# A change to a kernel

A Trainium2 kernel in Tile. Each change is traced through the code before it is run; then its result is given, and at the end why.

## The inputs

From the reference program:

~~~python
D_MODEL = 1024
BATCH = 1
SEQ = 1024
DEPTH = 1
ML_H = 4
ML_HD = D_MODEL // 8
ML_W = ML_H * ML_HD
ML_CONV = 4
ML_CHUNK = 64
ATT_H = 8
ATT_KV = 2
ATT_HD = 64
ATT_W = ATT_H * ATT_HD
WINDOW = 128
ATT_BLOCK = WINDOW
ROPE_THETA = 10000.0
MIX_W = ML_W + ATT_W
IN_COLS = 4 * ML_W + 2 * ML_H + ATT_W + 2 * ATT_KV * ATT_HD
D_FF = 2816
FFN_CONV = 3
N_MOD = 6
RMS_EPS = 1e-6
kernel_name = "hybrid_mlstm_swa_convffn_layer"
_drawn_inputs = setup_inputs
def setup_inputs(seed: int = 0) -> dict:
    key = jax.random.key(seed)
    ks = jax.random.split(key, 24)
    f32 = jnp.float32
    nrm = lambda k, shp, s: jax.random.normal(k, shp, f32) * s
    gain = lambda k, shp: 1.0 + 0.05 * jax.random.normal(k, shp, f32)
    L = DEPTH
    f_bias = jnp.linspace(3.0, 6.0, ML_H, dtype=f32)[None, :] + nrm(ks[7], (L, ML_H), 0.1)
    return {
        "x": nrm(ks[0], (BATCH, SEQ, D_MODEL), 1.0),
        "c": nrm(ks[1], (BATCH, D_MODEL), 1.0),
        "w_ada": nrm(ks[2], (L, D_MODEL, N_MOD * D_MODEL), 0.5 * D_MODEL ** -0.5),
        "b_ada": nrm(ks[3], (L, N_MOD * D_MODEL), 0.02),
        "pre_mix_g": gain(ks[4], (L, D_MODEL)),
        "w_in": nrm(ks[5], (L, D_MODEL, IN_COLS), D_MODEL ** -0.5),
        "ml_conv_w": nrm(ks[6], (L, ML_CONV, 2 * ML_W), ML_CONV ** -0.5),
        "ml_conv_b": nrm(ks[8], (L, 2 * ML_W), 0.02),
        "ml_i_b": nrm(ks[9], (L, ML_H), 0.1),
        "ml_f_b": f_bias,
        "ml_norm_g": gain(ks[10], (L, ML_H, ML_HD)),
        "attn_sinks": nrm(ks[11], (L, ATT_H), 1.0),
        "attn_norm_g": gain(ks[12], (L, ATT_W)),
        "w_out": nrm(ks[13], (L, MIX_W, D_MODEL), MIX_W ** -0.5),
        "post_mix_g": gain(ks[14], (L, D_MODEL)),
        "pre_ffn_g": gain(ks[15], (L, D_MODEL)),
        "w_up": nrm(ks[16], (L, D_MODEL, 2 * D_FF), D_MODEL ** -0.5),
        "ffn_conv_w": nrm(ks[17], (L, FFN_CONV, 2 * D_FF), FFN_CONV ** -0.5),
        "ffn_conv_b": nrm(ks[18], (L, 2 * D_FF), 0.02),
        "w_down": nrm(ks[19], (L, D_FF, D_MODEL), D_FF ** -0.5),
        "post_ffn_g": gain(ks[20], (L, D_MODEL)),
    }
def setup_inputs(seed=0):
    import zlib
    import numpy as np
    out = dict(_drawn_inputs(seed))
    spreads = {}
    factors = {'pre_mix_g': 3.941,
     'ml_conv_b': 64.0,
     'ml_i_b': 200.0,
     'ml_norm_g': 7.908,
     'attn_sinks': 22.9,
     'attn_norm_g': 4.366,
     'post_mix_g': 4.058,
     'pre_ffn_g': 2.942,
     'ffn_conv_b': 7.449,
     'post_ffn_g': 4.208}
    for name, (base, spread) in spreads.items():
        noise = np.random.default_rng([zlib.crc32(name.encode()), seed]).standard_normal(out[name].shape)
        drawn = base * np.exp(spread * noise) if base else spread * noise
        out[name] = __import__('jax').numpy.asarray(drawn.astype(out[name].dtype))
    for name, factor in factors.items():
        out[name] = (out[name] * factor).astype(out[name].dtype)
    return out
~~~

## The kernel

This version passes the check below. Parts that the changes do not touch are left out, as marked.

~~~python
import math
from contextlib import ExitStack
import numpy as np
import concourse.bass as bass
import concourse.tile as tile
from concourse import mybir
from concourse._compat import with_exitstack
F32 = mybir.dt.float32
F32R = mybir.dt.float32r
AF = mybir.ActivationFunctionType
ALU = mybir.AluOpType
AX = mybir.AxisListType
PSUM = bass.MemoryType.PSUM
DRAM = bass.MemoryType.DRAM
P = 128
D = 1024
S = 1024
NB = S // P
KD = D // P
ML_H = 4
HD = 128
# ... lines 22 to 25 left out
NEG = -1e30
C_BADA = 0
C_PREMIX = C_BADA + 48
C_PREFFN = C_PREMIX + 8
# ... lines 30 to 36 left out
NCOL = C_FCB + 2 * NFF
# ... lines 38 to 42 left out
VW = HD + 2
ATT0 = ML_H * VW
MIXC = ATT0 + 512
@with_exitstack
def layer_kernel(
    ctx: ExitStack,
    tc: tile.TileContext,
# ... lines 50 to 55 stand in the diff
    w_up: bass.AP,
    w_down: bass.AP,
    cols: bass.AP,
    rows: bass.AP,
    consts: bass.AP,
    out: bass.AP,
    dbg=None,
):
    nc = tc.nc
    V, A, G, T = nc.vector, nc.scalar, nc.gpsimd, nc.tensor
    def f(ap):
        return ap.bitcast(F32)
    def bc(ap, axis, shape):
        return ap.unsqueeze(axis).to_broadcast(shape)
    def split(hi, lo, src, eng=V):
        return A.copy(hi, src), eng.tensor_tensor(lo, src, f(hi), op=ALU.subtract)
    def mm3(ps, lh, ll, rh, rl, first, last):
        T.matmul(ps, lh, rh, start=first, stop=False)
        T.matmul(ps, lh, rl, start=False, stop=False)
        return T.matmul(ps, ll, rh, start=False, stop=last)
    def rstd_of(dst, ssq, n):
        G.tensor_scalar(dst, ssq, 1.0 / n, EPS, op0=ALU.mult, op1=ALU.add)
        G.tensor_tensor(dst, dst, neghalf[:, : dst.shape[1]], op=ALU.pow)
    cp = ctx.enter_context(tc.tile_pool(name="const", bufs=1))
    drp = ctx.enter_context(tc.tile_pool(name="scratch", bufs=1, space=DRAM))
    ident = cp.tile([P, P], F32, name="ident")
    cv = cp.tile([P, NCOL], F32, name="cv")
    rw = cp.tile([P, 16], F32, name="rw")
    ones = cp.tile([P, P], F32, name="ones")
    neghalf = cp.tile([P, 8], F32, name="neghalf")
    mod = cp.tile([P, 48], F32, name="mod")
    gains = cp.tile([P, 4, 8], F32, name="gains")
# ... lines 88 to 94 stand in the diff
    wp = ctx.enter_context(tc.tile_pool(name="w", bufs=1))
    px = ctx.enter_context(tc.tile_pool(name="psum_x", bufs=1, space=PSUM))
    adap = tc.alloc_tile_pool(name="ada", bufs=1, side="right")
    py = tc.alloc_tile_pool(name="psum_y", bufs=1, space=PSUM)
    mm = lambda name: px.tile([P, 512], F32, tag="mm", bufs=2, name=name)
    pB = lambda name: px.tile([P, 512], F32, tag="B", bufs=2, name=name)
    pA = lambda name: py.tile([P, 512], F32, tag="A", bufs=2, name=name)
# ... lines 102 to 104 left out
    def transposed_pair(i, name):
        return tuple(hp.tile([P, KD, 512], F32R, tag=f"{part}{i}", name=f"{name}{part}{i}") for part in ("hi", "lo"))
# ... lines 107 to 110 left out
    def w_unit(src, w, name, engs=(V,), dst=None):
        raw = w_raw(f"{name}raw")
        nc.sync.dma_start(raw[:, :w], src)
        hi, lo = (dst or w_pair)(name)
        n = w // len(engs)
        for i, eng in enumerate(engs):
            s = slice(i * n, (i + 1) * n)
            split(hi[:, s], lo[:, s], raw[:, s], eng)
        return hi, lo
    cb = adap.tile([P, D], F32, name="cb")
    ubk = adap.tile([P, 4 + S], F32, name="ubk")
    yp = tc.alloc_tile_pool(name="first_qk", bufs=1, side="right")
# ... lines 123 to 128 stand in the diff
        nc.sync.dma_start(w, w_ada[j * P : (j + 1) * P, :])
        return w
    def ada_sum(j, w):
        return V.scalar_tensor_tensor(w, w, 0.5, cb, op0=ALU.mult, op1=ALU.mult, accum_out=mod[:, j : j + 1])
    def behind(dma, mm_):
        tc.add_manual_dep(dma.ins, mm_.ins.name, mybir.DependencyInfo(mybir.DependencyClass.Sync, mybir.DependencyReason.DATA), reason="load in step")
    def order(later, earlier):
        tc.add_manual_dep(later.ins, earlier.ins.name, mybir.DependencyInfo(mybir.DependencyClass.NoSync, mybir.DependencyReason.DATA), reason="order")
    def mod_shift(part, k0, k1):
        s = slice(8 * part + k0, 8 * part + k1)
        V.tensor_tensor(mod[:, s], mod[:, s], cv[:, C_BADA + 8 * part + k0 : C_BADA + 8 * part + k1], op=ALU.add)
    def mod_gain(dst, part, base, k0, k1, plus):
        mod_shift(part, k0, k1)
        V.scalar_tensor_tensor(
            dst[:, k0:k1], mod[:, 8 * part + k0 : 8 * part + k1], plus,
            cv[:, base + k0 : base + k1], op0=ALU.add, op1=ALU.mult,
        )
    units = []
    NU = 22
    def ensure(n):
        while len(units) < min(n, NU):
            u = len(units)
# ... lines 151 to 157 stand in the diff
    ssq = cp.tile([P, NB], F32, name="ssq")
    rst = cp.tile([P, NB], F32, name="rst")
    gb = cp.tile([P, KD], F32, name="gb")
    xs = [block_tile(b, f"x{b}")[:, :D] for b in range(NB)]
    def x_load(b):
        nc.sync.dma_start(xs[b], x[b * P : (b + 1) * P, :])
    def ada_tile(i, j):
        i = i if i < 10 else (i - 10) ^ 1
        if i < 2:
            return ap0.tile([P, D], F32, tag=f"w{i}", name=f"ada{j}")
        return block_tile(i - 2, f"ada{j}")[:, :D]
    adas = {}
    def ada_pair(k, which=(0, 1)):
        for i in which:
            j = (8 + k, k)[i]
            adas[j] = ada_load(j, ada_tile(2 * k + i, j))
    first = []
    def first_load(u, i):
        if len(first) <= u:
            raw = w_raw(f"w{u}raw")
            units.append(w_pair(f"w{u}"))
            first.append((raw, *units[u]))
        c = slice(512 * i, 512 * (i + 1))
        nc.sync.dma_start(first[u][0][:, c], w_in[u][:, c])
    def first_split(u, i):
# ... lines 183 to 188 stand in the diff
        x_load(b)
    nc.sync.dma_start(cv, cols)
    ada_pair(0, (0,))
    x_load(6)
    x_load(7)
    ada_pair(0, (1,))
# ... lines 195 to 200 left out
    nc.sync.dma_start(rw, rows.to_broadcast([P, 16]))
# ... lines 202 to 206 left out
    def x_turn(b):
        V.tensor_scalar(xs[b], xs[b], rst[:, b : b + 1], None, op0=ALU.mult)
        for h in range(2):
            ps = xps[b, h] = (mm, pB)[h](f"xtp{b}")
            for i in range(4):
                T.transpose(ps[:, i * P : (i + 1) * P], xs[b][:, (4 * h + i) * P : (4 * h + i + 1) * P], ident)
    def x_evac(b, h, copy):
        copy(xT[:, 4 * h : 4 * h + 4, b * P : (b + 1) * P], xps[b, h].rearrange("p (a b) -> p a b", a=4))
    def shift_gain(k):
        c = slice(k, k + 1)
        V.tensor_tensor(mod[:, c], mod[:, c], cv[:, C_BADA + k : C_BADA + k + 1], op=ALU.add)
        V.scalar_tensor_tensor(g_mix[:, c], mod[:, 8 + k : 9 + k], cv[:, C_PREMIX + k : C_PREMIX + k + 1], gb[:, c], op0=ALU.mult, op1=ALU.add)
    def h_part(k, t):
        c = slice(k, k + 1)
        hk = xT[:, k, 512 * t : 512 * (t + 1)]
        hi, lo = (part[:, k, :] for part in hT[t])
        return (
            lambda: A.activation(hk, hk, AF.Identity, bias=mod[:, c], scale=g_mix[:, c]),
            lambda: V.tensor_scalar(hk, hk, g_mix[:, c], mod[:, c], op0=ALU.mult, op1=ALU.add),
            lambda: A.copy(hi, hk),
            lambda: V.tensor_tensor(lo, hk, f(hi), op=ALU.subtract),
        )
    C_, D_ = A.copy, V.tensor_copy
# ... lines 230 to 235 stand in the diff
        for i in range(4):
            k = 4 * h + i
            T.matmul(cbs[h][:, i * P : (i + 1) * P], ident[:KD, k : k + 1].to_broadcast([KD, P]), ch8, start=True, stop=True)
    x_turn(0)
    x_square(1)
    x_turn(1)
    x_square(2)
# ... lines 243 to 260 stand in the diff
    w0[0]()
    h0[2]()
    w0[1]()
    h0[3]()
    x_evac(6, 0, C_)
    x_evac(7, 0, D_)
    w1[0]()
# ... lines 268 to 275 stand in the diff
            yield
        shift_gain(k)
    for _ in ada_sums(1):
        pass
    def h_chunk(k):
        if k and k + 3 < KD:
            ada_pair(k + 3)
        sums = ada_sums(k + 2) if k + 2 < KD else iter(())
        if k + 1 < KD:
            for t in range(2):
# ... lines 286 to 288 left out
                next(sums, None)
                rest()
        next(sums, None)
# ... lines 292 to 295 left out
        ensure({1: 3, 3: 4}.get(k, 0))
    ada_left = list(range(16, 48))
    def ada_bg(pool, after=None):
        j = ada_left.pop(0)
        did = ada_sum(j, ada_load(j, pool.tile([P, D], F32, tag="w", bufs=2, name=f"ada{j}")))
        if after is not None:
            order(did, after)
    ends = {}
    def token_group(u, n, evac):
        (h0, l0), (h1, l1) = units[u], units[u + 1]
        uh = [h0[:, : 4 * n].rearrange("p (k n) -> p k n", k=4), h1[:, : 4 * n].rearrange("p (k n) -> p k n", k=4)]
        ul = [l0[:, : 4 * n].rearrange("p (k n) -> p k n", k=4), l1[:, : 4 * n].rearrange("p (k n) -> p k n", k=4)]
        pairs = [(b, h) for p in (0, NB - 2) for h in range(2) for b in (p, p + 1)]
        todo = pairs[:4] + [(b, h) for b in range(2, NB - 2) for h in range(2)] + pairs[4:]
        tiles = {}
        for b, h in todo:
            hi, lo = hT[b // 4]
            ts = slice((b % 4) * P, (b % 4 + 1) * P)
# ... lines 314 to 316 left out
            for k in range(4 * h, 4 * h + 4):
                ends[u, b] = mm3(ps[:, :n], hi[:, k, ts], lo[:, k, ts], uh[h][:, k % 4, :], ul[h][:, k % 4, :], k == 0, k == KD - 1)
            if h:
                evac(b, ps)
    pkv = [p(f"kv{i}") for i in range(2) for p in (pA, pC)]
    pv = [p(f"v{i}") for i in range(2) for p in (mm, pB)]
    def passes(k):
        if k == 0:
            return [(n, b) for t in range(2) for n in range(2) for b in range(4 * t, 4 * t + 4)]
        return [(n, b) for n in ((0, 1) if k < KD - 1 else (1, 0)) for b in range(NB)]
    for k in range(KD):
        h_chunk(k)
        for n, b in passes(k):
                hi, lo = hT[b // 4]
                ts = slice((b % 4) * P, (b % 4 + 1) * P)
                uh, ul = (part[:, (k % 4) * 256 : (k % 4 + 1) * 256] for part in units[2 * (k // 4) + n])
                ps = (pkv, pv)[n][b // 2][:, 256 * (b % 2) : 256 * (b % 2 + 1)]
                mm3(ps, hi[:, k, ts], lo[:, k, ts], uh, ul, k == 0 and b % 2 == 0, k == KD - 1 and b % 2 == 1)
    V.tensor_scalar(nsink, rw[:, 8:16], -1.0, None, op0=ALU.mult)
    front.__exit__(None, None, None)
    ap0.release()
    mix = [block_tile(b, f"mix{b}") for b in range(NB)]
    vscale = 0.25 / math.sqrt(HD)
    def mix_v(b):
        return mix[b][:, :ATT0].rearrange("p (h v) -> p h v", h=ML_H)
    def mix_chunk(b, k):
        return mix_v(b)[:, k, :HD] if k < ML_H else mix[b][:, ATT0 + (k - ML_H) * P : ATT0 + (k - ML_H + 1) * P]
    ap_ = tc.alloc_tile_pool(name="att", bufs=1, side="right")
    khi = ap_.tile([P, S], F32R, name="khi")
    klo = ap_.tile([P, S], F32R, name="klo")
    vat = ap_.tile([P, NB, 2, 65], F32, name="vat")
    G.memset(vat[:, :, :, 64:65], 1.0)
    trig = ap_.tile([P, 2, NB, 32], F32, name="trig")
    nc.scalar.dma_start(trig.rearrange("p t b f -> p (t b f)"), consts[:, K_COS:])
    cos, sin = trig[:, 0], trig[:, 1]
    gates = cp.tile([P, 64], F32, name="gates")
    def rope(dst, src, b, nh):
        cb_ = cos[:, b, :].unsqueeze(1).unsqueeze(1).to_broadcast([P, nh, 2, 32])
        sb_ = sin[:, b, :].unsqueeze(1).to_broadcast([P, nh, 32])
        ta = ap_.tile([P, 256], F32, tag="ra", bufs=2, name=f"ra{b}_{nh}")
        tb = ap_.tile([P, 256], F32, tag="rb", bufs=2, name=f"rb{b}_{nh}")
        ta = ta[:, : nh * 64].rearrange("p (h t f) -> p h t f", h=nh, t=2)
        tb = tb[:, : nh * 64].rearrange("p (h t f) -> p h t f", h=nh, t=2)
        V.tensor_tensor(ta, src, cb_, op=ALU.mult)
        V.tensor_tensor(tb[:, :, 0, :], src[:, :, 1, :], sb_, op=ALU.mult)
# ... lines 362 to 374 stand in the diff
    G.memset(later, 1.0)
    G.affine_select(later, later, pattern=[[1, P]], compare_op=ALU.is_ge, fill=0.0, base=-1, channel_multiplier=-1)
    rsta = cp.tile([P, NB], F32, name="rsta")
    marks = []
    def att_front(gi, b, ps):
        qr = ap_.tile([P, 256], F32, tag="qr", bufs=2, name=f"qr{gi}_{b}")
        rope(qr.rearrange("p (h t f) -> p h t f", h=4, t=2),
             ps[:, :256].rearrange("p (h t f) -> p h t f", h=4, t=2), b, 4)
        pq = pB(f"pq{gi}_{b}")
        for i in range(2):
            T.transpose(pq[:, i * P : (i + 1) * P], qr[:, i * P : (i + 1) * P], ident)
        qhi = ap_.tile([P, 256], F32R, tag="qhi", bufs=2, name=f"qhi{gi}_{b}")
        qlo = ap_.tile([P, 256], F32R, tag="qlo", bufs=2, name=f"qlo{gi}_{b}")
        A.activation(qhi, pq[:, :256], AF.Copy, scale=0.125)
        marks.append(V.scalar_tensor_tensor(qlo, pq[:, :256], 0.125, f(qhi), op0=ALU.mult, op1=ALU.subtract))
        ngm = ap_.tile([P, 4], F32, tag="ngm", bufs=3, name=f"ngm{gi}_{b}")
        mx = ap_.tile([P, 4], F32, tag="mx", bufs=3, name=f"mx{gi}_{b}")
        es = ap_.tile([P, 4], F32, tag="es", bufs=4, name=f"es{gi}_{b}")
        sinks = rw[:, 8:16].rearrange("p (v j) -> p j v", v=2)[:, 2 * gi : 2 * gi + 2, :]
        nsk = nsink.rearrange("p (v j) -> p j v", v=2)[:, 2 * gi : 2 * gi + 2, :]
        sm = ap_.tile([P, 4, P], F32, tag="sm", bufs=4, name=f"sm{gi}_{b}")
        kn = P if b == 0 else 2 * P
        ks = slice((b + 1) * P - kn, (b + 1) * P)
        pss = [pA(f"s{gi}_{b}_{v}")[:, : 2 * kn].rearrange("p (j k) -> p j k", j=2) for v in range(2)]
        for i in range(2):
            for n, (qt, kt) in enumerate(((qhi, khi), (qhi, klo), (qlo, khi))):
                for v in range(2):
                    r = slice(64 * v, 64 * v + 64)
                    T.matmul(pss[v][:, i, :], qt[r, i * P : (i + 1) * P], kt[r, ks], start=n == 0, stop=n == 2)
        smv = sm.rearrange("p (j v) k -> p v j k", v=2)
        for v in range(2):
            si = smv[:, v]
            if b == 0:
                A.copy(si, pss[v])
                G.affine_select(si, si, pattern=[[0, 2], [-1, P]], compare_op=ALU.is_ge, fill=NEG, base=0, channel_multiplier=1)
            else:
                A.copy(si, pss[v][:, :, P:])
                V.copy_predicated(si, bc(later.bitcast(mybir.dt.uint32), 1, [P, 2, P]), pss[v][:, :, :P])
        V.tensor_reduce(mx, sm, axis=AX.X, op=ALU.max)
        V.scalar_tensor_tensor(ngm.rearrange("p (j v) -> p j v", v=2), mx.rearrange("p (j v) -> p j v", v=2), -1.0, nsk, op0=ALU.mult, op1=ALU.min)
        for i in range(4):
            A.activation(sm[:, i, :], sm[:, i, :], AF.Exp, bias=ngm[:, i : i + 1])
        V.tensor_tensor(es.rearrange("p (j v) -> p j v", v=2), ngm.rearrange("p (j v) -> p j v", v=2), sinks, op=ALU.add)
        A.activation(es, es, AF.Exp)
        return sm, es
    def att_back(gi, b, sm, den):
        pt = pB(f"pt{gi}_{b}").rearrange("p (a b) -> p a b", a=4)
        for i in range(4):
            T.transpose(pt[:, i, :], sm[:, i, :], ident)
        pT = ap_.tile([P, 4, P], F32, tag="pT", bufs=4, name=f"pT{gi}_{b}")
        A.copy(pT, pt)
        pTs = [(pT, vat[:, max(b - 1, 0)])]
        if b:
            pN = ap_.tile([P, 4, P], F32, tag="pT", bufs=4, name=f"pN{gi}_{b}")
            G.affine_select(pN, pT, pattern=[[0, 4], [1, P]], compare_op=ALU.is_ge, fill=0.0, base=0, channel_multiplier=-1)
            G.affine_select(pT, pT, pattern=[[0, 4], [-1, P]], compare_op=ALU.is_ge, fill=0.0, base=-1, channel_multiplier=1)
            pTs.insert(0, (pN, vat[:, b]))
        po = pC(f"po{gi}_{b}")[:, :260].rearrange("p (j v d) -> p j v d", j=2, v=2)
        for i in range(4):
            for n, (pt_, va) in enumerate(pTs):
                T.matmul(po[:, i // 2, i % 2, :], pt_[:, i, :], va[:, i % 2, :], start=n == 0, stop=n == len(pTs) - 1)
        V.tensor_tensor(den.rearrange("p (j v) -> p j v", v=2), den.rearrange("p (j v) -> p j v", v=2), po[:, :, :, 64], op=ALU.add)
        V.reciprocal(den, den)
        V.tensor_tensor(
            mix[b][:, ATT0:].rearrange("p (v g j d) -> p g v j d", v=2, g=2, j=2)[:, gi],
            po.rearrange("p j v d -> p v j d")[:, :, :, :64],
            bc(den.rearrange("p (j v) -> p v j", v=2), 3, [P, 2, 2, 64]),
            op=ALU.mult,
        )
        if gi == 1:
            sq = ap_.tile([P, 4, P], F32, tag="sm", bufs=4, name=f"asq{b}")
            A.activation(sq.rearrange("p a b -> p (a b)"), mix[b][:, ATT0:], AF.Square, accum_out=ssq[:, b : b + 1])
            rstd_of(rsta[:, b : b + 1], ssq[:, b : b + 1], 512)
# ... lines 448 to 466 stand in the diff
        def ev(b, ps):
            pending.append((gi, b, *att_front(gi, b, ps)))
            for _ in range(1 + gi):
                ada_bg(ap_, marks[-1])
            if len(pending) > 2:
                att_back(*pending.pop(0))
            if gi == 1 and b == 3:
                rows_.extend(gates_rows())
            if gi == 1 and b == 7:
                gates_columns(*rows_)
# ... lines 477 to 485 stand in the diff
    gi_ = gates[:, 0:32]
    gf_ = gates[:, 32:64]
    tA = cut(0, 32, P)
    tB = cut(32, 32, P)
    tC = cut(64, 32, P)
    V.scalar_tensor_tensor(tA, gf_, -1.0, gf_, op0=ALU.mult, op1=ALU.min)
    A.activation(tA, tA, AF.Exp)
    V.tensor_scalar(tB, tA, 2.0, None, op0=ALU.add)
    V.reciprocal(tB, tB)
    V.tensor_tensor(tA, tA, tB, op=ALU.mult)
    V.tensor_tensor(tB, tA, tA, op=ALU.mult)
# ... lines 497 to 499 left out
    V.scalar_tensor_tensor(tC, tC, 1.0, tA, op0=ALU.add, op1=ALU.mult)
    V.tensor_scalar(tA, gf_, 0.0, None, op0=ALU.min)
    V.scalar_tensor_tensor(tC, tC, -2.0, tA, op0=ALU.mult, op1=ALU.add)
    def gates_rows():
        pg = pC("pg")
        order(T.transpose(pg[:32, 0:P], gi_, ident), ends[8, 3])
        T.transpose(pg[:32, P : 2 * P], tC, ident)
        irow = cut(96, P)
        brow = cut(224, P)
# ... lines 509 to 514 stand in the diff
        V.tensor_tensor(arow, irow, brow, op=ALU.subtract)
        V.tensor_tensor_scan(crow, arow, arow, NEG, op0=ALU.max, op1=ALU.max)
        t1 = cut(736, R)
        t2 = cut(768, R)
        t3 = cut(800, R)
        mrow = cut(832, R)
        mcol = cut(864, R)
# ... lines 522 to 525 left out
        V.tensor_copy(t1[:, 0:1], crow[:, P - 1 : P])
        V.transpose(t3, t1)
        for h in range(ML_H):
            V.tensor_tensor_scan(
                mrow[0:1, 8 * h + 1 : 8 * h + 8], t3[0:1, 8 * h : 8 * h + 7], t2[0:1, 8 * h : 8 * h + 7], 0.0,
                op0=ALU.max, op1=ALU.add,
            )
# ... lines 533 to 539 stand in the diff
        A.activation(frow, brow, AF.Exp)
        A.activation(wrow, arow, AF.Exp, bias=urow[:, P - 1 : P])
        A.activation(t1[:, 0:1], mprev, AF.Exp, bias=urow[:, P - 1 : P])
        return arow, frow, wrow, t1, t2, t3, mprev
    def gates_columns(arow, frow, wrow, t1, t2, t3, mprev):
        pg2 = pC("pg2")
        for i, r in enumerate((arow, frow, wrow)):
            turned = T.transpose(pg2[:, 32 * i : 32 * i + 32], r, ident[:R, :R])
# ... lines 548 to 558 stand in the diff
    lp = tc.alloc_tile_pool(name="ml", bufs=1, side="right")
    def conv_chunk(u, ch, name):
        hi, lo = units[u]
        hi = hi[:, :1024].rearrange("p (k n) -> p k n", k=8)
        lo = lo[:, :1024].rearrange("p (k n) -> p k n", k=8)
        kind, h = name[0], ch % 4
        if kind == "q":
            ub = wp.tile([P, 4 + S], F32, tag="ub", bufs=1, name=f"ub{name}")
        else:
            ub = ubk if h % 2 == 0 else lp.tile([P, 4 + S], F32, tag="ubk", name=f"ub{name}")
        V.memset(ub[:, 0:4], 0.0)
        for t in range(2):
            ps = mm(f"cv{name}_{t}")
            for k in range(KD):
                mm3(ps, hi[:, k, :], lo[:, k, :], hT[t][0][:, k, :], hT[t][1][:, k, :], k == 0, k == KD - 1)
            A.copy(ub[:, 4 + 512 * t : 4 + 512 * (t + 1)], ps)
        y = (yp, lp)[h % 2].tile([P, S], F32, tag=f"y{kind}", name=f"y{name}")
        w = lambda i: cv[:, C_MLCW + 4 * ch + i : C_MLCW + 4 * ch + i + 1]
        A.activation(y, ub[:, 4 : 4 + S], AF.Identity, bias=cv[:, C_MLCB + ch : C_MLCB + ch + 1], scale=w(3))
        for i in range(3):
            V.scalar_tensor_tensor(y, ub[:, 1 + i : 1 + i + S], w(i), y, op0=ALU.mult, op1=ALU.add)
        z = ub[:, 4 : 4 + S]
        A.activation(z, y, AF.Tanh, scale=0.5)
# ... lines 582 to 607 stand in the diff
                bs = slice((4 * g + i) * P, (4 * g + i + 1) * P)
                T.matmul(pS[:, i * P : (i + 1) * P], k[:, bs], q[:, bs], start=True, stop=True)
                T.transpose(pK[:, i * P : (i + 1) * P], k[:, bs], ident)
            sq = lp.tile([P, 4, P], F32, tag="sq", bufs=2, name=f"sq{h}_{g}")
            V.tensor_tensor(sq, pS.rearrange("p (a b) -> p a b", a=4), dm, op=ALU.mult)
            kw = lp.tile([P, 4, P], F32, tag="kw", bufs=2, name=f"kw{h}_{g}")
            V.tensor_tensor(kw, pK.rearrange("p (a b) -> p a b", a=4), bc(ws_c[:, cs], 2, [P, 4, P]), op=ALU.mult)
            for i in range(4):
                b = 4 * g + i
                v = mix_v(b)[:, h, : HD + 1]
                tot = pC(f"tot{h}_{b}")
                T.matmul(tot[:, : HD + 1], sq[:, i, :], v, start=True, stop=b == 0)
                if b > 0:
                    T.matmul(tot[:, : HD + 1], qw[:, i, :], Cst, start=False, stop=True)
                if b < NB - 1:
                    st = pB(f"st{h}_{b}")
                    T.matmul(st[:, : HD + 1], kw[:, i, :], v, start=True, stop=True)
                    Cn = lp.tile([P, 130], F32, tag="C", bufs=3, name=f"C{h}_{b}")
                    if b == 0:
                        V.tensor_copy(Cn[:, : HD + 1], st[:, : HD + 1])
# ... lines 628 to 640 stand in the diff
            V.tensor_tensor(sm, sm, tm, op=ALU.mult)
            rstd_of(sm, sm, HD)
            V.scalar_tensor_tensor(tm, sm, 0.5, tm, op0=ALU.mult, op1=ALU.mult)
            for b in range(4 * g, 4 * g + 4):
                G.tensor_scalar(mix_chunk(b, h), mix_chunk(b, h), tmp[:, b : b + 1], 0.0, op0=ALU.mult, op1=ALU.add)
    def o_group(u, p):
        def ev(b, ps):
            g3 = ps[:, :256].rearrange("p (h v) -> p h v", h=2)
            A.activation(g3, g3, AF.Tanh, scale=0.5)
            ms = mix_v(b)[:, 2 * p : 2 * p + 2, :HD]
            V.scalar_tensor_tensor(ms, g3, 1.0, ms, op0=ALU.add, op1=ALU.mult)
        token_group(u, 256, ev)
    u = 10
# ... lines 654 to 667 stand in the diff
    adap.release()
    py.release()
    op = tc.alloc_tile_pool(name="wout", bufs=1, side="right")
    for k in range(2):
        mod_gain(p_mix, 2, C_POSTMIX, 4 * k, 4 * k + 4, 0.0)
        mod_shift(3, 4 * k, 4 * k + 4)
        mod_gain(g_ffn, 4, C_PREFFN, 4 * k, 4 * k + 4, 1.0)
# ... lines 675 to 677 left out
    for i, col in enumerate((p_mix, p_ffn)):
        T.transpose(pr[:8, i * P : (i + 1) * P], col, ident)
    V.tensor_copy(prow, pr[:8, : 2 * P].rearrange("p (a b) -> p a b", a=2))
    for i in range(2):
        nc.sync.dma_start(g_dram[i : i + 1, :].rearrange("o (k c) -> (o k) c", k=KD), prow[:, i, :])
    def row_broadcast(i, name, after=None):
        t = wp.tile([P, 4 + S], F32, tag="ub", name=name)[:, :D]
        dma = nc.sync.dma_start(t, g_dram[i : i + 1, :].to_broadcast([P, D]))
# ... lines 686 to 689 left out
    ensure(u + 3)
    o_group(u, 0)
    ensure(u + 4)
    wo = []
    for k in range(KD):
        raw = w_raw(f"woraw{k}")
        nc.sync.dma_start(raw[:, :D], w_out[k * P : (k + 1) * P, :])
        wo.append([op.tile([P, D], F32R, name=f"wo{part}{k}") for part in ("hi", "lo")])
        split(*wo[k], raw[:, :D], G if k % 2 == 0 else V)
    o_group(u + 2, 1)
    py = tc.alloc_tile_pool(name="psum_z", bufs=1, space=PSUM)
    pU = lambda name: py.tile([P, D], F32, tag="u", bufs=2, name=name)
    halves = [slice(512 * h, 512 * (h + 1)) for h in range(2)]
    ssb = cp.tile([P, 2, NB], F32, name="ssb")
    rsb = cp.tile([P, 2, NB], F32, name="rsb")
# ... lines 705 to 707 left out
    F = [hp.tile([P, KD, 512], F32, tag=tag, name=f"F{i}") for i, tag in enumerate(("hi1", "lo1"))]
    def mix_t(b):
        mhi, mlo = (t[:, :D].rearrange("p (a b) -> p a b", a=KD) for t in w_pair(f"mt{b}"))
        for h in range(2):
            ps = pB(f"mtp{b}_{h}")
            for i in range(4):
                k = 4 * h + i
                T.transpose(ps[:, i * P : (i + 1) * P], mix_chunk(b, k), ident)
            for i in range(4):
                k = 4 * h + i
                gc = cv[:, C_MIXG + k : C_MIXG + k + 1]
                A.activation(mhi[:, k, :], ps[:, i * P : (i + 1) * P], AF.Copy, scale=gc)
# ... lines 720 to 745 left out
    def up_tees(j):
        if j not in tees:
            g, v = up_raw(j, 0), up_raw(j, 1)
            t12, t34 = (mixp.tile([P, MIXC], F32, tag=f"mix{3 + i}", name=f"T{j}_{i}") for i in range(2))
# ... lines 750 to 757 left out
    def fensure(n):
        for at in range(len(wq), min(n, len(flat))):
# ... lines 760 to 770 left out
            splits.append(split(w[:, 0], w[:, 1], src))
# ... lines 772 to 776 left out
    def pair_sums(b):
        ts = slice(b * P, (b + 1) * P)
        f11, f12, f21, f22 = F[0][:, :4, ts], F[0][:, 4:, ts], F[1][:, :4, ts], F[1][:, 4:, ts]
        s1, s2, s3, s4 = (t.rearrange("p (a b) -> p a b", a=4) for i in PAIR[b] for t in half_tiles(i, f"s{i}_{b}"))
        V.tensor_tensor(s1, f21, f22, op=ALU.add)
        V.tensor_tensor(s2, s1, f11, op=ALU.subtract)
        V.tensor_tensor(s3, f11, f21, op=ALU.subtract)
        V.tensor_tensor(s4, f12, s2, op=ALU.subtract)
        return s1, s2, s3, s4
    def rstd(dst, ssq):
        V.tensor_scalar(dst, ssq, 1.0 / D, EPS, op0=ALU.mult, op1=ALU.add)
        G.tensor_tensor(dst, dst, neghalf[:, :1], op=ALU.pow)
    sums = []
    mts = [mix_t(0)]
    for b in range(NB):
        if b + 1 < NB:
            mts.append(mix_t(b + 1))
        mhi, mlo = mts[b]
        if b >= NB - 3:
            fensure(2 * (b - NB + 4))
# ... lines 797 to 799 left out
        for cs in halves:
            for k in range(KD):
                mm3(y[:, cs], mhi[:, k, :], mlo[:, k, :], wo[k][0][:, cs], wo[k][1][:, cs], k == 0, k == KD - 1)
        m = 0 if b == 6 else b
        t = block_tile(m, f"t{b}")[:, :D]
        A.activation(t, y, AF.Square, accum_out=ssb[:, 0, b : b + 1])
# ... lines 806 to 808 left out
        V.tensor_tensor(xb, xb, t, op=ALU.add)
        nc.scalar.dma_start(x1_dram[b * P : (b + 1) * P, :], xb)
        t = block_tile(m, f"tq{b}")[:, :D]
        A.activation(t, xb, AF.Square, accum_out=ssb[:, 1, b : b + 1])
# ... lines 813 to 815 left out
        ts = slice((b % 4) * P, (b % 4 + 1) * P)
        for h in range(2):
            ps = mm(f"ht{b}_{h}")
            th = t[:, 512 * h : 512 * (h + 1)]
            for i in range(4):
                T.transpose(ps[:, i * P : (i + 1) * P], th[:, i * P : (i + 1) * P], ident)
            for i in range(4):
                k = 4 * h + i
                e, src = F[b // 4][:, k, ts], ps[:, i * P : (i + 1) * P]
                if h == 0:
                    V.tensor_scalar(e, src, g_ffn[:, k : k + 1], mod[:, 24 + k : 25 + k], op0=ALU.mult, op1=ALU.add)
                else:
                    A.activation(e, src, AF.Identity, bias=mod[:, 24 + k : 25 + k], scale=g_ffn[:, k : k + 1])
# ... lines 829 to 831 left out
        if 4 <= b < 7:
            sums.append(pair_sums(b - 4))
    op.release()
    sp = tc.alloc_tile_pool(name="sums", bufs=1, side="right")
    S1, S2, S3, S4 = (pair_tile(sp, f"S{i}", f"S{i}") for i in (1, 2, 3, 4))
    def pair_split(b):
        ts = slice(b * P, (b + 1) * P)
        for s, dst in zip(sums[b], (S1, S2, S3, S4)):
# ... lines 840 to 845 left out
    def up_product(ps, j, i, first, last):
        fensure(flat.index((j, i)) + 6)
        w, a = wq[j, i], left[i]
        for k in range(4):
            ks = slice(k * P, (k + 1) * P)
            st, en = first and k == 0, last and k == 3
            T.matmul(ps, w[:, 0, ks], a[:, 0, k, :], start=st, stop=False, skip_group_check=True)
            T.matmul(ps, w[:, 0, ks], a[:, 1, k, :], start=False, stop=False, skip_group_check=True)
            ends = T.matmul(ps, w[:, 1, ks], a[:, 0, k, :], start=False, stop=en, skip_group_check=True)
        hist.append(ends)
    def conv3(src, ch, t):
        w = lambda i: cv[:, C_FCW + 3 * ch + i : C_FCW + 3 * ch + i + 1]
        A.activation(t, src, AF.Identity, bias=cv[:, C_FCB + ch : C_FCB + ch + 1], scale=w(2))
        for tap in (1, 0):
            sh = 2 - tap
            V.scalar_tensor_tensor(t[:, sh:], src[:, : S - sh], w(tap), t[:, sh:], op0=ALU.mult, op1=ALU.add)
    NP = 11
    a_dram = drp.tile([7, NP, P, 512], F32, name="a_dram")
    PLANE = {1: 0, 7: 1, 2: 2, 4: 3, 5: 4, 6: 5, 3: 6}
    aT = {}
    def ff_tile(tag, name):
        pool, kw = (wp, dict(bufs=1)) if tag == "ub" else (wp, dict(bufs=3)) if tag == "lo" else (mixp, {})
        n = {"ub": 4 + S, "lo": 4 * VG}.get(tag, MIXC)
        return pool.tile([P, n], F32, tag=tag, name=name, **kw)[:, :D]
    gate_c = {}
    def up_early(j):
        ps = pB(f"e{j}")
        ug = ff_tile(("mix0", "ub", "lo", "lo")[j], f"ug{j}")
        up_product(ps, j, 1, True, True)
        A.copy(ug[:, 512:], ps)
# ... lines 876 to 878 left out
    def up(j):
# ... lines 880 to 908 left out
        V.tensor_tensor(yg, yg, yv, op=ALU.mult)
        aT[j] = yg
        if j % 2:
# ... lines 912 to 914 left out
            tags = ("lo", "ub") if j == 1 else ("lo", "lo") if j < NFF - 1 else ("mix3", "mix4")
# ... lines 916 to 927 left out
    sums.append(pair_sums(3))
# ... lines 929 to 939 left out
    def resident(r):
        if r not in rb:
            if r in HOME:
                mates = [q for q in HOME if HOME[q] == HOME[r]]
                t = hp.tile([P, 2, 4, 512], F32, tag=HOME[r], name=f"rb{r}")
                rb.update({q: t[:, n] for n, q in enumerate(mates)})
# ... lines 946 to 951 left out
    units = [(i, r) for i in (1, 2, 5, 6, 7, 3, 4) for r in range(NP)]
# ... lines 953 to 990 left out
    def densure(n):
        for at in range(len(uq), min(n, len(units))):
            i, r = units[at]
            a, w = d_source(i, r)
            pair = []
            for part, src in (("A", a), ("B", w)):
                t = d_slot(f"{part}{i}_{r}")
                split(t[:, 0], t[:, 1], src)
                pair.append(t)
            uq[i, r] = pair
    def d_unit(ps, i, r, first, last, tbs):
        a, w = uq[i, r]
        for tb in tbs:
            ts = slice(tb * P, (tb + 1) * P)
            T.matmul(ps[tb], a[:, 0, ts], w[:, 0], start=first and r == 0, stop=False, skip_group_check=True)
            T.matmul(ps[tb], a[:, 0, ts], w[:, 1], start=False, stop=False, skip_group_check=True)
            ends = T.matmul(ps[tb], a[:, 1, ts], w[:, 0], start=False, stop=last and r == NP - 1, skip_group_check=True)
        hist.append(ends)
    def d_product(ps, i, first, n=NP):
        for r in range(n):
            densure(units.index((i, r)) + AHEAD)
# ... lines 1012 to 1018 left out
    for tb in range(4):
        A.copy(sn[tb], X[tb])
# ... lines 1021 to 1029 left out
    for tb in range(4):
        A.copy(s5[tb], Y[tb])
    d_product(X, 6, False)
    for tb in range(4):
        A.copy(sn[tb], X[tb])
# ... lines 1035 to 1037 left out
    for tb in range(4):
        V.tensor_tensor(c22[tb], s5[tb], X[tb], op=ALU.add)
        A.activation(s5[tb], c22[tb], AF.Square, accum_out=ssb[:, 1, 4 + tb : 5 + tb])
        V.tensor_scalar(ssb[:, 1, 4 + tb : 5 + tb], ssb[:, 1, 4 + tb : 5 + tb], D * EPS, None, op0=ALU.add)
        V.tensor_tensor(c22[tb], c22[tb], g2b[:, 512:], op=ALU.mult)
        x1s.append(ff_tile(f"mix{4 + tb}", f"x1_{tb}"))
# ... lines 1044 to 1049 left out
    for r in range(NP - TAIL, NP):
        densure(units.index((4, r)) + 1)
# ... lines 1052 to 1054 left out
        A.activation(junk, y0[tb], AF.Square, accum_out=ssb[:, 0, tb : tb + 1])
        rstd_of(rs, ssb[:, 0, tb : tb + 1], D)
        V.tensor_tensor(y0[tb], y0[tb], g2b, op=ALU.mult)
        V.scalar_tensor_tensor(y0[tb], y0[tb], rs, x1s[tb], op0=ALU.mult, op1=ALU.add)
        nc.sync.dma_start(out[tb * P : (tb + 1) * P, :], y0[tb])
    x1s = []
    for tb in range(4):
        x1s.append(ff_tile(f"mix{4 + tb}", f"x1_{4 + tb}"))
        nc.sync.dma_start(x1s[tb], x1_dram[(4 + tb) * P : (5 + tb) * P, :])
    for n, tb in enumerate((2, 0, 1, 3)):
# ... lines 1065 to 1069 left out
        A.activation(junk, X[tb], AF.Square, accum_out=ssb[:, 0, b : b + 1])
        V.tensor_tensor(yg, X[tb], g2b[:, :512], op=ALU.mult)
        V.tensor_scalar(rs, s2[:, 0:1], s2[:, 1:2], 1.0 / D, op0=ALU.add, op1=ALU.mult)
        G.tensor_tensor(rs, rs, neghalf[:, :1], op=ALU.pow)
        for h, src in enumerate((yg, c22[tb])):
# ... lines 1075 to 1078 left out
def _constants():
    k = np.zeros((P, NCONST), np.float32)
    k[:, K_ID : K_ID + P] = np.eye(P, dtype=np.float32)
    half = 32
    inv = (10000.0 ** (-np.arange(half) / half)).astype(np.float32)
    ang = np.arange(S, dtype=np.float32)[:, None] * inv[None, :]
    for base, fn in ((K_COS, np.cos), (K_SIN, np.sin)):
        t = fn(ang.astype(np.float64)).astype(np.float32).reshape(NB, P, half)
        k[:, base : base + NB * half] = t.transpose(1, 0, 2).reshape(P, NB * half)
    return k
def _columns(v):
    return v.reshape(-1, P).T
def _layout(inputs):
    g = {n: np.asarray(a) for n, a in inputs.items()}
    w_in = g["w_in"][0]
    qk, vm, om, gt, qa, ka, va = np.split(w_in, [1024, 1536, 2048, 2056, 2568, 2696], axis=1)
    heads = [0, 4, 1, 5, 2, 6, 3, 7]
    qa = np.concatenate([qa[:, 64 * h : 64 * h + 64] for h in heads], axis=1)
    half_units = lambda w: w.reshape(2, 4, P, w.shape[1]).transpose(0, 2, 1, 3).reshape(2, P, -1)
    chunk_unit = lambda w: w.reshape(1, KD, P, w.shape[1]).transpose(0, 2, 1, 3).reshape(1, P, -1)
    w_vg = half_units(np.concatenate([vm[:, :256], gt], axis=1))
    pair = [half_units(np.concatenate([ka, va], axis=1)), half_units(vm[:, 256:])]
    parts = [w[i : i + 1] for i in range(2) for w in pair]
    parts += [half_units(qa[:, :256]), half_units(qa[:, 256:])]
    for h in range(ML_H):
        parts.append(chunk_unit(qk[:, 128 * h : 128 * h + 128]))
        parts.append(chunk_unit(qk[:, 512 + 128 * h : 512 + 128 * h + 128]))
    for p in range(2):
        parts.append(half_units(om[:, 256 * p : 256 * p + 256]))
    w_up = g["w_up"][0].reshape(KD, P, 2, NFF, P).transpose(3, 2, 1, 0, 4).reshape(2 * NFF, P, D)
    cv = np.concatenate(
        [
            _columns(g["b_ada"][0]),
            _columns(g["pre_mix_g"][0]),
            _columns(g["pre_ffn_g"][0]),
            _columns(g["post_mix_g"][0]),
            _columns(g["post_ffn_g"][0]),
            _columns(g["ml_norm_g"][0].reshape(-1)),
            _columns(g["attn_norm_g"][0]),
            g["ml_conv_w"][0].reshape(4, 8, P).transpose(2, 1, 0).reshape(P, 32),
            _columns(g["ml_conv_b"][0]),
            g["ffn_conv_w"][0].reshape(3, 2 * NFF, P).transpose(2, 1, 0).reshape(P, 6 * NFF),
            _columns(g["ffn_conv_b"][0]),
# ... lines 1122 to 1132 stand in the diff
        "w_up": w_up,
        "w_down": g["w_down"][0],
        "cols": cv,
        "rows": rows,
        "consts": _constants(),
    }
def kernel(**inputs):
# ... lines 1140 to 1143 left out
    for name, a in _layout(inputs).items():
        a = np.ascontiguousarray(a)
        arrays[f"in_{name}_dram"] = a
        args.append(nc.dram_tensor(f"in_{name}_dram", a.shape, mybir.dt.from_np(a.dtype), kind="ExternalInput").ap())
    args.append(nc.dram_tensor("out_dram", (S, D), F32, kind="ExternalOutput").ap())
# ... lines 1149 to 1151 left out
    return r.results[0]["out_dram"].reshape(1, S, D)
~~~

## The check

Each version is built for the chip and then run in the instruction-level simulator with its race detector on. The run must end, and the outputs must be finite and agree with the reference within bounds. A version can fail by a data race, a semaphore race, a deadlock, NaN or inf, wrong values, a read of memory that it has not written, or a refusal by the build. The simulator fills memory that was never written with NaN and refuses most reads of bytes that still belong to an earlier tile. Tile gives a tile its slot at its first write; tiles of one tag take their slots in the order in which the code first writes them, while other ready work may be reordered; a deadlock over slots is found when the kernel is built.

## Change 1, to the kernel above

~~~diff
--- before.py
+++ after.py
@@ -50,6 +50,7 @@
     x: bass.AP,
     w_ada: bass.AP,
     c: bass.AP,
+    ccol: bass.AP,
     w_vg: bass.AP,
     w_in: bass.AP,
     w_out: bass.AP,
@@ -88,7 +89,7 @@
     nsink = cp.tile([P, 8], F32, name="nsink")
     g_mix, g_ffn, p_mix, p_ffn = (gains[:, i, :] for i in range(4))
     g_dram = drp.tile([2, D], F32, name="g_dram")
-    u_dram = drp.tile([32, P], F32, name="u_dram")
+    u_dram = drp.tile([2, 32, P], F32, name="u_dram")
     x1_dram = drp.tile([S, D], F32, name="x1_dram")
     hp = ctx.enter_context(tc.tile_pool(name="hT", bufs=1))
     mixp = ctx.enter_context(tc.tile_pool(name="mix", bufs=1))
@@ -123,6 +124,7 @@
     ap0 = tc.alloc_tile_pool(name="start", bufs=1, side="right")
     xT = ap0.tile([P, KD, S], F32, name="xT")
     ch8, th8 = (ap0.tile([KD, P], F32, name=n) for n in ("ch8", "th8"))
+    cc8, tc8 = (ap0.tile([P, KD], F32, name=n) for n in ("cc8", "tc8"))
     V.memset(ones, 1.0)
     V.memset(neghalf, -0.5)
     def ada_load(j, w):
@@ -151,7 +153,7 @@
             if u in (4, 5):
                 units.append(w_unit(w_vg[u - 4], 4 * VG, f"w{u}"))
             else:
-                units.append(w_unit(w_in[u if u < 4 else u - 2], 1024, f"w{u}", (G if u >= 10 else V,)))
+                units.append(w_unit(w_in[u if u < 4 else u - 2], 1024, f"w{u}"))
     front = tc.manual_schedule()
     front.__enter__()
     hT = [transposed_pair(i, "hT") for i in range(2)]
@@ -183,6 +185,7 @@
         raw, hi, lo = (t[:, 512 * i : 512 * (i + 1)] for t in first[u])
         return lambda: A.copy(hi, raw), lambda: V.tensor_tensor(lo, raw, f(hi), op=ALU.subtract)
     nc.scalar.dma_start(ch8, c.rearrange("o (k m) -> (o k) m", k=KD))
+    nc.scalar.dma_start(cc8, ccol)
     x_load(0)
     nc.sync.dma_start(ident, consts[:, K_ID : K_ID + P])
     for b in range(1, 6):
@@ -230,6 +233,9 @@
     x_square(0)
     A.activation(th8, ch8, AF.Tanh, scale=0.5)
     V.scalar_tensor_tensor(ch8, th8, 1.0, ch8, op0=ALU.add, op1=ALU.mult)
+    A.activation(tc8, cc8, AF.Tanh, scale=0.5)
+    V.scalar_tensor_tensor(cc8, tc8, 1.0, cc8, op0=ALU.add, op1=ALU.mult)
+    V.tensor_scalar(cc8, cc8, 0.5, None, op0=ALU.mult)
     cbs = []
     for h in range(2):
         cbs.append((mm, pB)[h](f"cb{h}"))
@@ -243,18 +249,25 @@
     for h in range(2):
         A.copy(cb[:, 512 * h : 512 * (h + 1)], cbs[h])
     x_evac(0, 1, D_)
+    mps = []
+    def ada_product(j):
+        if not mps:
+            mps.append(pA("mod0"))
+        for k in range(KD):
+            T.matmul(mps[0][:, j : j + 1], adas[j][:, k * P : (k + 1) * P], cc8[:, k : k + 1], start=k == 0, stop=k == KD - 1)
     for b in range(2, NB):
         x_turn(b)
         if b + 1 < NB:
             x_square(b + 1)
         x_evac(b - 2, 0, C_)
-        x_evac(b - 1, 1, D_)
+        x_evac(b - 1, 1, D_ if b < 6 else C_)
         if b == 5:
             V.scalar_tensor_tensor(gb, cv[:, C_BADA + 8 : C_BADA + 16], 1.0, cv[:, C_PREMIX : C_PREMIX + 8], op0=ALU.add, op1=ALU.mult)
-            ada_sum(8, adas[8])
+            ada_product(8)
         if b == 6:
-            ada_sum(0, adas[0])
-            shift_gain(0)
+            ada_product(0)
+    V.tensor_tensor(mod[:, 0:1], mps[0][:, 0:1], cv[:, C_BADA : C_BADA + 1], op=ALU.add)
+    V.scalar_tensor_tensor(g_mix[:, 0:1], mps[0][:, 8:9], cv[:, C_PREMIX : C_PREMIX + 1], gb[:, 0:1], op0=ALU.mult, op1=ALU.add)
     h0, h1 = h_part(0, 0), h_part(0, 1)
     w0, w1 = first_split(0, 0), first_split(1, 0)
     h0[1]()
@@ -268,8 +281,8 @@
     w1[1]()
     h1[1]()
     h1[2]()
-    x_evac(7, 1, D_)
     h1[3]()
+    x_evac(7, 1, C_)
     def ada_sums(k):
         for j in (8 + k, k):
             ada_sum(j, adas[j])
@@ -362,13 +375,16 @@
         V.tensor_tensor(tb[:, :, 1, :], src[:, :, 0, :], sb_, op=ALU.mult)
         G.tensor_tensor(dst[:, :, 0, :], ta[:, :, 0, :], tb[:, :, 0, :], op=ALU.subtract)
         G.tensor_tensor(dst[:, :, 1, :], ta[:, :, 1, :], tb[:, :, 1, :], op=ALU.add)
-    def kv_evac(b, ps):
-        kr = ap_.tile([P, 256], F32, tag="qr", bufs=2, name=f"kr{b}")
+    krs = {}
+    def k_turn(b):
+        ps = pkv[b // 2][:, 256 * (b % 2) : 256 * (b % 2 + 1)]
+        kr = krs[b] = ap_.tile([P, 256], F32, tag="qr", bufs=2, name=f"kr{b}")
         rope(kr[:, :P].rearrange("p (h t f) -> p h t f", h=2, t=2),
              ps[:, :P].rearrange("p (h t f) -> p h t f", h=2, t=2), b, 2)
         A.copy(vat[:, b, :, :64], ps[:, P : 2 * P].rearrange("p (v d) -> p v d", v=2))
+    def k_split(b):
         pk = pB(f"pk{b}")
-        T.transpose(pk[:, :P], kr[:, :P], ident)
+        T.transpose(pk[:, :P], krs[b][:, :P], ident)
         ts = slice(b * P, (b + 1) * P)
         split(khi[:, ts], klo[:, ts], pk[:, :P])
     later = ap_.tile([P, P], F32, name="later")
@@ -448,19 +464,28 @@
             G.tensor_scalar(mix[b][:, ATT0:], mix[b][:, ATT0:], rsta[:, b : b + 1], 0.0, op0=ALU.mult, op1=ALU.add)
     def v_evac(b, p, ps):
         A.activation(mix_v(b)[:, 2 * p : 2 * p + 2, :HD], ps.rearrange("p (h v) -> p h v", h=2), AF.Copy, scale=vscale)
+    second = tc.manual_schedule(engines={mybir.EngineType.DVE})
+    second.__enter__()
     ensure(6)
     for b in range(NB):
         v_evac(b, 1, pv[b // 2][:, 256 * (b % 2) : 256 * (b % 2 + 1)])
-    for b in range(NB):
-        kv_evac(b, pkv[b // 2][:, 256 * (b % 2) : 256 * (b % 2 + 1)])
     def v_gates(b, ps):
         v_evac(b, 0, ps[:, :256])
         A.copy(gates.rearrange("p (g b) -> p g b", g=8)[:, :, b], ps[:, 256:264])
+        if b + 2 < NB:
+            k_turn(b + 2)
+        k_split(b)
+        ada_bg(ap_)
+        if b == 3:
+            ensure(7)
     for b in range(NB):
         G.memset(mix_v(b)[:, :, HD : HD + 1], vscale)
+    k_turn(0)
+    k_turn(1)
     token_group(4, VG, v_gates)
     V.tensor_tensor(gates.rearrange("p (g b) -> p g b", g=8), gates.rearrange("p (g b) -> p g b", g=8), bc(rw[:, 0:8], 2, [P, 8, NB]), op=ALU.add)
-    ensure(7)
+    ensure(8)
+    second.__exit__(None, None, None)
     rows_ = []
     def att_group(u, gi):
         pending = []
@@ -477,9 +502,8 @@
         token_group(u, 256, ev)
         while pending:
             att_back(*pending.pop(0))
-    ensure(8)
     att_group(6, 0)
-    gcol = cp.tile([P, 5, 32], F32, name="gcol")
+    gcol = cp.tile([P, 4, 32], F32, name="gcol")
     gt_ = yp.tile([P, D], F32, tag="yk", name="gate_rows")
     R = 32
     cut = lambda i, n, r=R: gt_[:r, i : i + n]
@@ -509,6 +533,7 @@
         arow = cut(352, P)
         crow = cut(480, P)
         urow = cut(608, P)
+        erow = cut(896, P)
         V.tensor_copy(irow, pg[:R, 0:P])
         V.tensor_copy(arow, pg[:R, P : 2 * P])
         V.tensor_tensor_scan(brow, ones[:R, :], arow, 0.0, op0=ALU.mult, op1=ALU.add)
@@ -533,7 +558,9 @@
         V.transpose(mcol, mrow)
         mprev = mcol[:, 0:1]
         V.tensor_scalar(urow, crow, mprev, -1.0, op0=ALU.max, op1=ALU.mult)
-        nc.sync.dma_start(u_dram, urow)
+        A.activation(erow, urow, AF.Exp, bias=mprev)
+        for i, r in enumerate((urow, erow)):
+            nc.sync.dma_start(u_dram[i], r)
         V.tensor_tensor(brow, urow, brow, op=ALU.subtract)
         frow = irow
         wrow = crow
@@ -548,11 +575,9 @@
             if i == 0:
                 order(turned, ends[8, 7])
         V.tensor_scalar(t2, ident[:R, :R], t1[:, 0:1], None, op0=ALU.mult)
-        V.tensor_scalar(t3, ident[:R, :R], mprev, None, op0=ALU.mult)
         T.matmul(pg2[:, 96:128], ones[:R, :], t2, start=True, stop=True)
-        T.matmul(pg2[:, 128:160], ones[:R, :], t3, start=True, stop=True)
-        V.tensor_copy(gcol, pg2[:, 0:160].rearrange("p (a b) -> p a b", a=5))
-    a_c, fl_c, ws_c, dec_c, mp_c = (gcol[:, i, :] for i in range(5))
+        V.tensor_copy(gcol, pg2[:, 0:128].rearrange("p (a b) -> p a b", a=4))
+    a_c, fl_c, ws_c, dec_c = (gcol[:, i, :] for i in range(4))
     ensure(10)
     att_group(8, 1)
     ap_.release()
@@ -582,26 +607,24 @@
         V.scalar_tensor_tensor(y, z, 1.0, y, op0=ALU.add, op1=ALU.mult)
         return y
     def ml_head(h, q, k):
-        ub = lp.tile([P, NB, P], F32, tag="U", bufs=1, name=f"U{h}")
+        ub = lp.tile([P, 2, NB, P], F32, tag="U", bufs=2, name=f"U{h}")
         nc.sync.dma_start(
-            ub.rearrange("p a b -> p (a b)"),
-            u_dram[8 * h : 8 * h + 8, :].rearrange("(o a) b -> o (a b)", o=1).to_broadcast([P, S]),
+            ub.rearrange("p i a b -> p i (a b)"),
+            u_dram[:, 8 * h : 8 * h + 8, :].rearrange("i a b -> i (a b)").unsqueeze(0).to_broadcast([P, 2, S]),
         )
+        G.affine_select(ub[:, 0], ub[:, 0], pattern=[[0, NB], [1, P]], compare_op=ALU.is_ge, fill=NEG, base=0, channel_multiplier=-1)
         sums = lp.tile([P, 8], F32, tag="sums", bufs=2, name=f"sums{h}")
-        den = lp.tile([P, 8], F32, tag="mden", bufs=2, name=f"mden{h}")
         tmp = lp.tile([P, 8], F32, tag="mtmp", bufs=2, name=f"mtmp{h}")
         Cst = None
         for g in range(2):
             cs = slice(8 * h + 4 * g, 8 * h + 4 * g + 4)
-            us = ub[:, 4 * g : 4 * g + 4, :]
+            us, es = (ub[:, i, 4 * g : 4 * g + 4, :] for i in range(2))
             dm = lp.tile([P, 4, P], F32, tag="dm", bufs=2, name=f"dm{h}_{g}")
-            G.tensor_tensor(dm, us, bc(a_c[:, cs], 2, [P, 4, P]), op=ALU.add)
-            G.affine_select(dm, dm, pattern=[[0, 4], [1, P]], compare_op=ALU.is_ge, fill=NEG, base=0, channel_multiplier=-1)
-            A.activation(dm, dm, AF.Exp)
+            for i in range(4):
+                c = 8 * h + 4 * g + i
+                A.activation(dm[:, i, :], us[:, i, :], AF.Exp, bias=a_c[:, c : c + 1])
             qw = lp.tile([P, 4, P], F32, tag="qw", bufs=2, name=f"qw{h}_{g}")
-            G.tensor_tensor(qw, us, bc(mp_c[:, cs], 2, [P, 4, P]), op=ALU.add)
-            A.activation(qw, qw, AF.Exp)
-            G.tensor_tensor(qw, qw, q[:, 512 * g : 512 * (g + 1)].rearrange("p (a b) -> p a b", a=4), op=ALU.mult)
+            G.tensor_tensor(qw, es, q[:, 512 * g : 512 * (g + 1)].rearrange("p (a b) -> p a b", a=4), op=ALU.mult)
             pS = pA(f"mS{h}_{g}")
             pK = pB(f"mK{h}_{g}")
             for i in range(4):
@@ -628,13 +651,13 @@
                     else:
                         V.scalar_tensor_tensor(Cn[:, : HD + 1], Cst, dec_c[:, 8 * h + b : 8 * h + b + 1], st[:, : HD + 1], op0=ALU.mult, op1=ALU.add)
                     Cst = Cn[:, : HD + 1]
-                A.copy(mix_chunk(b, h), tot[:, :HD])
-                V.tensor_copy(den[:, b : b + 1], tot[:, HD : HD + 1])
+                A.copy(mix_v(b)[:, h, : HD + 1], tot[:, : HD + 1])
+                de = mix_v(b)[:, h, HD : HD + 1]
+                V.scalar_tensor_tensor(tmp[:, b : b + 1], de, -1.0, de, op0=ALU.mult, op1=ALU.max)
                 jk = lp.tile([P, P], F32, tag="jk", bufs=1, name=f"jk{h}_{b}")
                 A.activation(jk, tot[:, :HD], AF.Square, accum_out=sums[:, b : b + 1])
             gs = slice(4 * g, 4 * g + 4)
-            tm, de, sm = tmp[:, gs], den[:, gs], sums[:, gs]
-            V.scalar_tensor_tensor(tm, de, -1.0, de, op0=ALU.mult, op1=ALU.max)
+            tm, sm = tmp[:, gs], sums[:, gs]
             V.tensor_tensor(tm, tm, fl_c[:, cs], op=ALU.max)
             V.reciprocal(tm, tm)
             V.tensor_tensor(sm, sm, tm, op=ALU.mult)
@@ -654,14 +677,10 @@
     for h in range(ML_H):
         ensure(u + 2)
         q = conv_chunk(u, h, f"q{h}")
-        for _ in range((2, 1, 1, 1)[h]):
-            ada_bg(lp)
         u += 1
         ensure(u + 2)
         k = conv_chunk(u, 4 + h, f"k{h}")
         u += 1
-        for _ in range((0, 1, 1, 1)[h]):
-            ada_bg(lp)
         ml_head(h, q, k)
     lp.release()
     yp.release()
@@ -1122,11 +1141,16 @@
         ],
         axis=1,
     )
+    w_ada = np.ascontiguousarray(g["w_ada"][0].T)
+    for j in (0, 8):
+        b = slice(j * P, (j + 1) * P)
+        w_ada[b] = g["w_ada"][0][:, b].reshape(KD, P, P).transpose(1, 0, 2).reshape(P, D)
     rows = np.concatenate([g["ml_i_b"][0], g["ml_f_b"][0], g["attn_sinks"][0]])[None, :]
     return {
         "x": g["x"].reshape(S, D),
-        "w_ada": g["w_ada"][0].T,
+        "w_ada": w_ada,
         "c": g["c"].reshape(1, D),
+        "ccol": _columns(g["c"]),
         "w_vg": w_vg,
         "w_in": np.concatenate(parts, axis=0),
         "w_out": g["w_out"][0],
~~~

### Trace

1. Inventory, in diff order.
 - New DRAM input `ccol`.
 - `u_dram` becomes `[2, 32, P]`.
 - New tiles `cc8`, `tc8` ([128, 8]) in `ap0`.
 - `ensure` splits units ≥ 10 on V instead of G.
 - A scalar-queue load fills `cc8`, then a silu chain runs on it.
 - `ada_product` puts modulation chunks 8 and 0 through PE into a tag "A" bank.
 - Some `x_evac` calls move from V to A.
 - `kv_evac` splits into `k_turn` and `k_split`, both inside a DVE-only manual schedule.
 - Eight `ada_bg` calls move there, and `ensure(7)`/`ensure(8)` move.
 - `gcol` drops to 4 columns; `erow` is new at column 896.
 - `U` becomes `[P, 2, NB, P]` with 2 bufs.
 - `den` goes, its value now held in column HD of `mix_v`.
 - The host repacks rows of `w_ada` for blocks 0 and 8.

2. Host inputs. The returned order is x, w_ada, c, ccol, w_vg, and the kernel's parameters have the same order. `_columns(g["c"])` gives `[p, k] = c[128k+p]`. The repacked block is `reshape(KD, P, P).transpose(1, 0, 2)`, so row p, column 128k+m holds `w[128k+p, 128j+m]`. The matmul for k contracts p between `adas[j][:, k*P:(k+1)*P]` and `cc8[:, k:k+1]`, which is the wanted sum over 128k+p. `cc8` ends as 0.5·(tanh(c/2)+1)·c, which is silu(c). The old sum used 0.5 times `cb`, with `cb` built from the undivided `ch8`; the scale agrees.

3. `ada_product` in PSUM. `mps[0]` is one "A" bank. The group for column 8 (b = 5) runs k = 0..7 and closes; the group for column 0 (b = 6) then starts. Does its start spoil column 8? The Trainium skill's PSUM page states that `first_mm` clears bits over the bank, not data, and column 8 receives no further addition, so its value stays. Each later V instruction takes one PSUM tensor input only. `gb` is written at b = 5, before its read. `adas[8]` and `adas[0]` are loaded by `ada_pair(0, (0,))` and `(1,)`. `mod[:, 8]` is now unwritten; its printed reader was `shift_gain(0)`, which is removed, and the printed `mod_gain`/`mod_shift` calls use other parts. `mod[:, 0:1]` is written before `h0[1]`.

4. Slots of "A". Order of first writes: mod0, then the two `pA` tiles of `pkv`. The second waits for mod0's two V reads, which come before every `h_chunk`. No cycle.

5. Evacuations, all inside `front`. At b = 6, A copies (4,0) then (5,1); at b = 7, (5,0) then (6,1). `x_turn(7)` needs the pB slot of (5,1), freed at b = 6, and the mm slot of (5,0); A's copy of (5,0) waits only on `x_turn(5)`. The copy (6,1) needs `x_turn(6)`, whose pB slot came from (4,1), evacuated at b = 5. The last `x_evac(7, 1, C_)` sits after `h1[3]`; it fills chunks 4..7 of block 7, while `h1` touches chunk 0. No chunk is read before its copy.

6. `k_turn`/`k_split` slots. Tag "qr" has 2 bufs: kr0, kr1, then `v_gates(0)` calls `k_turn(2)` before `k_split(0)`. Does kr2 hang on kr0? kr2's first write is `G.tensor_tensor(dst...)`; it waits for the PE transpose of kr0. That transpose needs kr0 (already made) and a pB bank, freed by `v_evac(b, 1)` on A. Only DVE is pinned. DVE meets ta2, tb2 first; those need the ra/rb slots of block 0, freed by G writing kr0. So DVE reaches the subtraction of `k_split(0)`.
 Middle trip b = 3: ta5 needs ta3's slot, read by G writing kr3, which waits on pk1's transpose, and that bank came from pv. Trip b = 5: ta7 waits on kr5, on pk3's transpose, on pk1's subtraction, issued earlier on DVE. Last trips b = 6, 7 add no `k_turn`. The chain always points backwards.

7. Token banks. The line allocating `ps` in `token_group` is left out. `att_group`'s callbacks draw on A, B and C and `pairs` goes two at a time, consistent with mm; that is not settled by a printed line. If it is mm, v_evac on A frees both slots before use.

8. `ensure` inside the region. `ff_tile` gives "lo" 3 bufs. `ensure(6)` makes units 4, 5, replacing 1 and 3. `ensure(7)` at b = 3 makes unit 6 over unit 2, whose readers are the k ≥ 4 passes, already issued. `ensure(8)` makes unit 7 over unit 4, after `token_group(4)`. DVE may wait there on PE, while PE's groups need only A for evacuation and nothing later on DVE.

9. Count of `ada_bg`. `ada_left` has 32. Now 8 in `v_gates`, 8 with gi = 0, 16 with gi = 1: 32. The eight removed from the heads match. Tag "w" in `ap_` reuses a slot after an earlier `ada_sum` in DVE order.

10. Gates. `erow` covers columns 896..1023 of a 1024-wide tile; `mcol` ends at 896, so no printed cut overlaps (lines 522–525 are left out). exp(urow + mprev) per row 8h+b equals the old broadcast us + mp. Both rows are stored to `u_dram[i]` and read back as `[P, 2, S]`, row and column order kept. `gcol` columns 0..127 still match `pg2`; column block 4 has no reader left.

11. `ml_head`. The mask keeps column ≥ partition on the u half only, before adding `a_c` as bias; NEG plus a gives exp 0, as before. Bias column c = 8h+4g+i. `es` is the second half, unmasked. `A.copy(mix_v(b)[:, h, : HD + 1], ...)` overwrites v including its vscale column; v's readers for that b, the `tot` and `st` matmuls, are traced earlier, so the write waits on them. `de` is read straight after and abs goes to `tmp[:, b]`; the group then takes the maximum with `fl_c`. Head stride is VW = 130, so head h+1 is untouched. Later reads use `:HD`.

12. Space. `lp` in bytes: ubk 4112, y 8192, U 16384, dm/qw/sq/kw 16384, C 1560, jk 512, about 128 small: 47272. `ap_`, which held the same place on the right side over the same pools, is khi/klo 8192, vat 4160, trig 2048, ra/rb/qr/qhi/qlo 10240, later 512, sm/pT/w 24576: 49728 plus small. The new `lp` is smaller. `ap0` grows by 64 bytes.

13. Weighing. The riskiest new access is kr2 taking kr0's slot before `k_split(0)` is written; it closes because the transpose of `krs[b]` waits on nothing later, and PE and G are not pinned. What remains open is the unseen `ps` line and how the builder treats a one-engine manual schedule. No printed line leads to a fault, so a pass is expected.

Verdict before the run: it passes the check (chance of passing: 81 in 100).

### Result

The version passed the check.

## Why change 1 passed

A near version produced NaN or inf:

~~~text
NonfiniteError: dt.float32@U0_3028_set+128:[[2048, 128], [1, 128]]_acted has 14 nonfinite elements, 0.08544921875%
~~~

From that version to this one:

~~~diff
--- before.py
+++ after.py
@@ -613,4 +613,5 @@
             u_dram[:, 8 * h : 8 * h + 8, :].rearrange("i a b -> i (a b)").unsqueeze(0).to_broadcast([P, 2, S]),
         )
+        G.affine_select(ub[:, 0], ub[:, 0], pattern=[[0, NB], [1, P]], compare_op=ALU.is_ge, fill=NEG, base=0, channel_multiplier=-1)
         sums = lp.tile([P, 8], F32, tag="sums", bufs=2, name=f"sums{h}")
         tmp = lp.tile([P, 8], F32, tag="mtmp", bufs=2, name=f"mtmp{h}")
@@ -623,5 +624,4 @@
                 c = 8 * h + 4 * g + i
                 A.activation(dm[:, i, :], us[:, i, :], AF.Exp, bias=a_c[:, c : c + 1])
-            G.affine_select(dm, dm, pattern=[[0, 4], [1, P]], compare_op=ALU.is_ge, fill=0.0, base=0, channel_multiplier=-1)
             qw = lp.tile([P, 4, P], F32, tag="qw", bufs=2, name=f"qw{h}_{g}")
             G.tensor_tensor(qw, es, q[:, 512 * g : 512 * (g + 1)].rearrange("p (a b) -> p a b", a=4), op=ALU.mult)
~~~

The easiest place to break is the exponential in `ml_head`. `A.activation(dm[:, i, :], us[:, i, :], AF.Exp, bias=a_c[:, c : c + 1])` forms u[t] + a[s], with s on the partition and t on the free axis. Where t ≥ s the sum cannot exceed 0: `crow` is the running maximum of `arow`, and `urow` is minus the larger of `crow` and `mprev`. Where t < s nothing bounds it, so Exp can overflow.

`G.affine_select(ub[:, 0], ub[:, 0], ... fill=NEG ...)` therefore puts -1e30 at t < s before the Exp, which then yields 0. The kernel before the change did likewise, filling `dm` with NEG ahead of its Exp.

The near version ran Exp on the unmasked `us` and zeroed `dm` afterwards with `fill=0.0`. Its message names the activation result for `U0` at offset 128 with row step 2048: head 0, first half of the tile, block 1. 14 of 128 × 128 = 16384 elements is the printed 0.0854%. By the bound these are likely all at t < s, where the later fill would have replaced them. The checker stops at the activation's own result. The rule that decides comes from the message together with the code's arithmetic. What a chip would do with the near version was not run.

The `es` half needs no mask, since `urow` + `mprev` is at most 0.

The trace in hindsight. Step 11 decided the matter: it saw the mask applied "on the u half only, before adding `a_c` as bias" and that NEG gives exp 0. It checked equality with the old code, though, and did not say that an unmasked Exp overflows at t < s, nor why t ≥ s and the unmasked `es` stay at or below 1. Step 13 named the `kr2` slot as the riskiest access, where the near run shows the mask order to be a real risk.

The recounts hold: 8 + 8 + 16 = 32 `ada_bg` calls, 47272 bytes for `lp`, 49728 for `ap_`.

Step 7 guessed the unseen `ps` line, step 8 took its slots from "lo" with `w_pair` left out, and step 10 noted missing lines. The pass shows that the build found no slot deadlock, including under the one-engine schedule; it does not show which tag `ps` uses.

To carry over. When a causal mask moves relative to an Exp, check that every unmasked exponent is bounded above before the Exp runs; a fill of 0 afterwards does not stop this checker from rejecting the infinite intermediate.
